# A change to a kernel

A Trainium2 kernel in raw Bass. Each change is traced through the code before it is run; then its result is given, and at the end why.

## The inputs

From the reference program:

~~~python
D_MODEL = 1024
BATCH = 1
SEQ = 1024
DEPTH = 1
D_MIX = D_MODEL
HEAD_DIM = 64
N_Q_HEADS = 8
N_KV_HEADS = 2
Q_PER_KV = N_Q_HEADS // N_KV_HEADS
D_ATTN = N_Q_HEADS * HEAD_DIM
D_CONV = D_MIX - D_ATTN
CONV_WIDTH = 31
WINDOW = 128
BLOCK = 128
N_BUCKETS = 32
MAX_EXACT = N_BUCKETS // 2
MAX_DISTANCE = 128
D_FF = int(math.ceil(8 * D_MODEL / 3 / 256) * 256)
EPS = 1e-6
D_Q = N_Q_HEADS * HEAD_DIM
D_KV = N_KV_HEADS * HEAD_DIM
D_IN = D_Q + 2 * D_KV + 2 * D_CONV
CHUNK = 64
Q_BLOCK = 128
MEM_LEN = 256
MLA_HEADS = 4
MLA_Q_RANK = 256
MLA_KV_RANK = 128
MLA_NOPE = 64
MLA_ROPE = 32
MLA_V = 128
ROPE_THETA = 10000.0
FOX_HEADS = 4
FOX_DIM = 64
CHK_HEADS = 4
CHK_DIM = 64
CHK_LEFT = 8
BAND = (CHK_LEFT + 1) * CHUNK
REL_MAX = 128
REL_SIZE = (CHUNK - 1) + REL_MAX + 1
A_WIDTH = MLA_HEADS * MLA_V
B_WIDTH = FOX_HEADS * FOX_DIM
C_WIDTH = CHK_HEADS * CHK_DIM
MIX_WIDTH = A_WIDTH + B_WIDTH + C_WIDTH
IN_WIDTH = sum(IN_SIZES)
CROSS_HEADS = 4
CROSS_DIM = 128
def setup_inputs(seed=0):
    out = dict(first_inputs(seed))
    for name, value in second_inputs(seed + 1).items():
        if name != "x":
            out[name + "_2"] = value
    return out
def setup_inputs(seed=0):
    import zlib
    import numpy as np
    out = dict(_drawn_inputs(seed))
    spreads = {}
    factors = {'attn_sinks': 8.0,
     'q_norm_2': 6.653,
     'norm_cross_2': 8.0,
     'norm_mem_2': 8.0,
     'norm_ffn_2': 2.757}
    for name, (base, spread) in spreads.items():
        noise = np.random.default_rng([zlib.crc32(name.encode()), seed]).standard_normal(out[name].shape)
        drawn = base * np.exp(spread * noise) if base else spread * noise
        out[name] = jnp.asarray(drawn.astype(out[name].dtype))
    for name, factor in factors.items():
        out[name] = (out[name] * factor).astype(out[name].dtype)
    return out
~~~

## The kernel

This version passes the check below. Parts that the changes do not touch are left out, as marked.

~~~python
import math
from contextlib import ExitStack
import numpy as np
import concourse.bass as bass
from concourse import mybir
F32 = mybir.dt.float32
F32R = mybir.dt.float32r
ACT = mybir.ActivationFunctionType
ALU = mybir.AluOpType
AX = mybir.AxisListType
S = 1024
D = 1024
NT = 8
# ... lines 14 to 19 left out
KB = 1024
RT = D ** -0.5
RING = 5
SCRATCH = 1024
class Signal:
    def __init__(self, port, sem, step=1):
        self.port, self.sem, self.step, self.n, self.at = port, sem, step, 0, {}
    def up(self, key):
        self.n += self.step
        self.at[key] = self.n
        if self.port is not None:
            self.port.newest = (self, key)
        return self.sem, self.step
# ... lines 33 to 41 left out
    def wait_ge(self, signal, key):
        if self.counting:
            return
        value = signal.at[key]
        if self.met.get(signal.sem.name, 0) < value:
            self.met[signal.sem.name] = value
            self.e.wait_ge(signal.sem, value)
# ... lines 49 to 54 left out
def constants():
    ident = np.eye(128, dtype=np.float32)
# ... lines 57 to 80 left out
def weight_chunks(I, t2):
    plan, first = [], {}
    def cols(w, c0, nk=8, n=128):
        src = w[:, c0:c0 + n].rearrange("(k p) c -> p k c", p=128)
        plan.append((nk * n, [(lambda s: s[:, 0:nk * n].rearrange("p (k c) -> p k c", k=nk), src)]))
    def rows(w, ks, ranges):
        width = sum(b - a for a, b in ranges)
# ... lines 88 to 113 left out
        first[name] = len(plan)
# ... lines 115 to 158 left out
        src = I["w_uq_2"][0][k * 128:(k + 1) * 128, :].rearrange("p (h c) -> p h c", h=4)
        for a, b, at in ((0, 96, 0), (80, 96, 96), (64, 80, 112)):
# ... lines 161 to 188 left out
def build(nc, ctx, I, out_dram):
    BASE = 16512
    off = {"stage": BASE, "wh": BASE + 8 * KB, "wl": BASE + (8 + 4 * RING) * KB}
# ... lines 192 to 197 left out
    def sb(name, shape, at, dt=F32):
        return nc.alloc_sbuf_tensor_at(name, shape, dt, offset=at)
    def big(name, shape, kb, dt=F32):
        return sb(name, shape, off["big"] + int(kb * KB), dt)
    P = ctx.enter_context(nc.psum_tensor("P", [128, 8, 512], F32))
    PF = P[:, :, :].rearrange("p b n -> p (b n)")
    stage = [sb(f"stage{i}", [128, 1024], off["stage"] + 4 * KB * i) for i in range(2)]
    WH = [sb(f"wh{i}", [128, 1024], off["wh"] + 4 * KB * i, F32R) for i in range(RING)]
    WL = [sb(f"wl{i}", [128, 1024], off["wl"] + 4 * KB * i, F32R) for i in range(RING)]
    WS = [sb(f"ws{i}", [128, 1024], off["wl"] + 4 * KB * i) for i in range(RING)]
    stage += [sb("stage2", [128, 1024], off["sg"]), big("stage3", [128, 1024], 72)]
    AH = sb("ah", [128, 8, 1024], off["ah"], F32R)
    AL = sb("al", [128, 8, 1024], off["al"], F32R)
    SG = [sb(f"sg{i}", [128, 512], off["sg"] + 2 * KB * i) for i in range(2)]
    at = off["small"]
# ... lines 213 to 217 left out
    ident, nhalf, epsc, sinks, nsink = (smalls[n] for n in ("ident", "nhalf", "epsc", "sinks", "nsink"))
    stats, causal, fbias = smalls["stats"], smalls["causal"], smalls["fbias"]
    ra = smalls["ra"][:, :].rearrange("p (a b) -> p a b", a=2)
    PE, AC, DV, PL = Port(), Port(), Port(), Port()
    SP = Port()
    engines = (PE, AC, DV, PL)
    def signal(port, name, step=1):
# ... lines 225 to 227 left out
    mm, tp, sc, pv = (signal(PE, "pe_" + n) for n in ("products", "transposes", "scores", "values"))
    wh, ah, cp, ex, sq, gl = (signal(AC, "act_" + n) for n in (
# ... lines 230 to 259 left out
    def col(at, n=1):
# ... lines 261 to 263 left out
    plan, first = weight_chunks(I, t2_dram)
# ... lines 265 to 309 left out
        for before in ring_before[user]:
# ... lines 311 to 333 left out
        before = slot_before[n]
# ... lines 335 to 342 left out
    def load_to(c):
        e = SP.e
        while loaded[0] < min(c + 1, len(plan)):
# ... lines 346 to 351 left out
            for dst, src in plan[n][1]:
                e.dma_start(dst(stage[place(n)]), src).then_inc(*l_stage[place(n)].up(n))
            loaded[0] += 1
    def send_to(c):
        e = AC.e
        while sent[0] < min(c + 1, len(plan)):
            n = sent[0]
            if in_sevens(n)[0] is None and in_downs(n)[0] is None:
                AC.wait_ge(l_stage[place(n)], n)
                ring_free(AC, (None, n))
                e.activation(WH[n % RING][:, 0:plan[n][0]], stage[place(n)][:, 0:plan[n][0]], ACT.Copy).then_inc(*wh.up(n))
# ... lines 363 to 392 left out
    def transposes(src, n, key, banks, ready):
        e = PE.e
        for g in range(0, n, 4):
            b, w = banks[g // 4], min(4, n - g)
            claim(b, al, (key, g))
            PE.wait_ge(l_const, "ident")
# ... lines 399 to 402 left out
    def transposed_hi(n, key, banks, t, k0, free=()):
        e = AC.e
        for g in range(0, n, 4):
# ... lines 406 to 409 left out
            e.activation(AH[:, k0 + g:k0 + g + w, 128 * t:128 * t + 128],
                         P[:, b, 0:128 * w].rearrange("p (k c) -> p k c", k=w), ACT.Copy).then_inc(*ah.up((key, g)))
    def transposed_lo(n, key, banks, t, k0):
        e = DV.e
        for g in range(0, n, 4):
            b, w = banks[g // 4], min(4, n - g)
            DV.wait_ge(ah, (key, g))
# ... lines 417 to 423 left out
    def columns_group(key, i, th, c, b, freed, rows, nk=8, last=1):
        claim(b, *freed)
        PE.wait_ge(*lows(c))
        wait_rows(PE, rows)
        W, w = WH[c % RING], WL[c % RING]
# ... lines 429 to 434 left out
    def columns_part(key, i, th, c, b, freed, rows, ks):
        if ks[0] == 0:
            claim(b, *freed)
            PE.wait_ge(*lows(c))
            wait_rows(PE, rows)
        W, w = WH[c % RING], WL[c % RING]
# ... lines 441 to 467 left out
    class Pass:
# ... lines 469 to 553 left out
        def freed(self, t):
# ... lines 555 to 595 left out
        kk, at = {"B11": (k, 0), "B21": (4 + k, 0), "B22": (4 + k, 512), "T1": (k, 512)}[op]
        return AH[:, kk, at:at + 512], AL[:, kk, at:at + 512]
    class PairedPass(Pass):
# ... lines 599 to 617 left out
        def bank(self, b):
# ... lines 619 to 635 left out
        def turn_act(self, u, banks):
            AC.wait_ge(mm, (self.name, 1, u))
            for i, op in enumerate(("B11", "B21")):
                AC.wait_ge(tp, ((self.name, u), 4 * i))
                AC.e.activation(self.whole(op, u), self.bank(banks[i]), ACT.Copy).then_inc(*cp.up((self.name, op, u)))
            for i, op in enumerate(("B11", "B21")):
                AC.wait_ge(cp, (self.name, op, u))
                AC.e.activation(self.part(op, u)[0], self.whole(op, u), ACT.Copy).then_inc(
                    *ah.up(((self.name, u), 4 * i)))
        def turn_dve(self, u, banks):
            for i, op in enumerate(("B11", "B21")):
                hi, lo = self.part(op, u)
                DV.wait_ge(ah, ((self.name, u), 4 * i))
                DV.e.tensor_tensor(lo, self.whole(op, u), hi.bitcast(F32), ALU.subtract).then_inc(
                    *al.up(((self.name, u), 4 * i)))
        def late_act(self, u):
            AC.wait_ge(tp, ((self.name, u + 4), 4))
            AC.wait_ge(mm, (self.name, 1, u + 4))
            AC.e.activation(self.part("B22", u)[0], self.bank(self.late_banks(u)[1]), ACT.Copy).then_inc(
                *ah.up((self.name, "B22", u)))
        def late_dve(self, u):
# ... lines 657 to 662 left out
            DV.wait_ge(ah, (self.name, "B22", u))
# ... lines 664 to 675 left out
        def upper_act(self, op, u):
# ... lines 677 to 681 left out
            AC.e.activation(self.part(op, u)[0], self.whole(op, u), ACT.Copy).then_inc(*ah.up((self.name, op, u)))
        def lower_dve(self, op, u):
            hi, lo = self.part(op, u)
            DV.wait_ge(ah, (self.name, op, u))
# ... lines 686 to 693 left out
    def rows_pe(ps, base, orders, slot, ready, last_turn=None):
# ... lines 695 to 783 left out
    def input_loads():
# ... lines 785 to 789 left out
        e.dma_start(ident[:, :], I["c_ident"]).then_inc(*l_const.up("ident"))
# ... lines 791 to 855 left out
    def u_units(c):
        base = first["u"] + 2 * c
        for th in range(2):
            for i in range(2):
                freed = (gl, ("u", c, th)) if i == 0 else (ev, ("u", c, th))
# ... lines 861 to 919 left out
    def one_tap(c, w, a, b):
        e = DV.e
        src, dst = hp[:, c, w + a:w + b], acc[:, c, a:b]
        key = (c, w) if b - a == 1024 else (c, w, a)
        if w == 0:
# ... lines 925 to 930 left out
            e.tensor_scalar(dst, src, cwt[:, c, 0:1], cwt[:, c, 31:32], ALU.mult, ALU.add).then_inc(*tap.up(key))
        else:
            DV.wait_ge(tap, last_tap[c])
            e.scalar_tensor_tensor(dst, src, cwt[:, c, w:w + 1], dst, ALU.mult, ALU.add).then_inc(*tap.up(key))
# ... lines 935 to 938 left out
    def mixer1_act():
# ... lines 940 to 986 left out
        for i, name in enumerate(KVQ):
# ... lines 988 to 991 left out
            if name == "q0":
                for g in range(2):
                    AC.wait_ge(tp, ("v1", g))
                    e.activation(v1[:, 4 * g:4 * g + 4, :], P[:, 2 + g, :].rearrange("p (t d) -> p t d", t=4),
                                 ACT.Copy).then_inc(*cp.up(("v1", g)))
# ... lines 997 to 1063 left out
    memx = [sb(f"memx{i}", [128, 1024], off["ah"] + (24 + 4 * i) * KB) for i in range(2)]
# ... lines 1065 to 1095 left out
        at = 128 + 48 * (n % 3)
        return [col(at + 8 * i, 8) for i in range(6)]
    def conv_cols(tb):
        at = 280 + 10 * (tb % 4)
# ... lines 1100 to 1113 left out
    def swa_pe():
        e = PE.e
        def scores(i):
            n, g = swa[i]
            W, b = swa_width(i), i % 2
# ... lines 1119 to 1127 left out
        def turns(i):
            W, b = swa_width(i), 3 + i % 2
            nb = W // 128
            claim(b, *((ev if swa_on_dve(i) else cp), ("swa_pt", i)))
            PE.wait_ge(ex, ("swa", i))
# ... lines 1133 to 1137 left out
        def values(i):
# ... lines 1139 to 1151 left out
            ins.then_inc(*pv.up(("swa", i)))
# ... lines 1153 to 1168 left out
        def mem_key(m):
# ... lines 1170 to 1173 left out
            W, w = WH[c % RING], WL[c % RING]
# ... lines 1175 to 1216 left out
    def swa_act():
        e = AC.e
        def turned(i):
            if not swa_on_dve(i):
                AC.wait_ge(tp, ("swa", i))
                if i >= 2:
                    AC.wait_ge(pv, ("swa", i - 2))
                out, in_ = swa_pt_view(i)
                e.activation(out, in_, ACT.Copy).then_inc(*cp.up(("swa_pt", i)))
        def exps(i):
            n, g = swa[i]
            W, s = swa_width(i), s1[i % 3]
# ... lines 1229 to 1233 left out
            ins.then_inc(*ex.up(("swa", i)))
            if g == 3:
                AC.wait_ge(sm, ("swa_es", n))
                e.activation(esum, es, ACT.Exp).then_inc(*ex.up(("swa_es", n)))
        for i in range(N1 + 3):
# ... lines 1239 to 1246 left out
            for tb in conv_step(i):
                AC.wait_ge(tp, ("yc", tb))
                e.activation(yc1[tb][:, :], P[:, SWA_BANK["yc", tb], :], ACT.Copy).then_inc(*cp.up(("yc", tb)))
# ... lines 1250 to 1256 left out
            if 8 <= i <= 11:
# ... lines 1258 to 1260 left out
                e.activation(MH[:, 4 * g:4 * g + 4, 128 * k:128 * k + 128],
                             P[:, SWA_BANK["mem", k, g], :].rearrange("p (k c) -> p k c", k=4), ACT.Copy).then_inc(*ah.up(("mem", k, g)))
            if 13 <= i <= 16:
                m = i - 13
                AC.wait_ge(mm, ("xk", m))
                e.activation(xk_out[:, m, :], P[:, SWA_BANK["xk", m], 0:256], ACT.Copy).then_inc(*cp.up(("xk", m)))
            if i in (18, 20):
                t = (i - 18) // 2
                AC.wait_ge(mm, ("xv", t))
                e.activation(xv_out[:, t, :], P[:, SWA_BANK["xv", t], :], ACT.Copy).then_inc(*cp.up(("xv", t)))
# ... lines 1271 to 1274 left out
    def swa_dve():
        e = DV.e
        def turned(i):
            if swa_on_dve(i):
                DV.wait_ge(tp, ("swa", i))
                DV.wait_ge(pv, ("swa", i - 2))
                out, in_ = swa_pt_view(i)
                e.tensor_copy(out, in_).then_inc(*ev.up(("swa_pt", i)))
        def outputs(n):
            rsum, esum = swa_rows(n)[0:2]
            den, rden = swa_rows(n)[4:6]
            DV.wait_ge(ex, ("swa", 4 * n + 3))
            DV.wait_ge(ex, ("swa_es", n))
# ... lines 1288 to 1291 left out
            DV.wait_ge(pv, ("swa", 4 * n + 3))
# ... lines 1293 to 1297 left out
        def maxima(i):
            n, g = swa[i]
            W, b, s = swa_width(i), i % 2, s1[i % 3]
# ... lines 1301 to 1331 left out
        for i in range(N1 + 3):
# ... lines 1333 to 1336 left out
            if 9 <= i <= 12:
                k, g = (i - 9) // 2, (i - 9) % 2
                DV.wait_ge(ah, ("mem", k, g))
# ... lines 1340 to 1390 left out
    def z_act(th, c):
# ... lines 1392 to 1400 left out
        AC.e.activation(ZH[:, c, cs], ZS[c][:, :], ACT.Copy).then_inc(*ah.up(("z", th, c)))
    def z_dve(th, c):
        cs = slice(512 * th, 512 * th + 512)
        DV.wait_ge(ah, ("z", th, c))
# ... lines 1405 to 1433 left out
    def pw_act():
        e = AC.e
        for th in range(2):
            for m in range(4):
                AC.wait_ge(mm, ("pw", th, m))
                AC.wait_ge(l_kv, "all")
                e.activation(AH[:, 4 + m, 512 * th:512 * th + 512], P[:, PW_BANKS[th][m], :], ACT.Copy).then_inc(
# ... lines 1441 to 1448 left out
    def pw_dve():
        e = DV.e
        for th in range(2):
            for m in range(4):
                cs = slice(512 * th, 512 * th + 512)
                DV.wait_ge(ah, ("pw", th, m))
# ... lines 1455 to 1465 left out
    def stored(port, name):
        for i in range(2):
            port.wait_ge(l_h[i], (name, (2 if name == "ffn1" else 6) + i))
# ... lines 1469 to 1485 left out
    class DownPass(Pass):
# ... lines 1487 to 1517 left out
        def square(self, t, key, cs, s):
            self.junk_free(AC, t)
            AC.e.activation(self.xn_of(t)[:, cs], CR[t][:, cs], ACT.Square, scale=RT, accum_out=s).then_inc(
                *sq.up((self.name, key, t)))
# ... lines 1522 to 1730 left out
    ES = {u: sb(f"es{i}", [128, 512], off["extra"] + 2 * KB * i) for i, u in enumerate(EARLY_SUMS)}
    ES[2, "S2"] = ES[0, "S2"]
    class Ffn:
# ... lines 1734 to 1794 left out
        def freed(self, m, op):
# ... lines 1796 to 1873 left out
        def upper(self, u):
# ... lines 1875 to 1883 left out
            AC.e.activation(hi, src, ACT.Copy).then_inc(*wh.up((self.name, (m, op))))
# ... lines 1885 to 1887 left out
        def copy(self, m):
# ... lines 1889 to 1893 left out
            AC.e.activation(self.block(m, "C22" if m >= 2 else "C12"), P[:, self.banks(m)[0], :], ACT.Copy).then_inc(
                *cp.up((self.name, m, "A11")))
        def copy_last(self, m):
            AC.wait_ge(mm, (self.name, (m, "S4")))
            AC.e.activation(SB[:, 2 + m, :], P[:, self.banks(m)[3], :], ACT.Copy).then_inc(*cp.up((self.name, m, "S4")))
        def silu(self, m, b):
            dst = self.block(m, b)
# ... lines 1901 to 1908 left out
            AC.e.activation(dst, src, ACT.Silu).then_inc(*gl.up((self.name, m, b)))
# ... lines 1910 to 1916 left out
        def act(self):
# ... lines 1918 to 1966 left out
            for u in range(4, len(DOWN) - 1):
# ... lines 1968 to 1970 left out
                if u == DOWN_AT["S1", HF - 1] + LEAD:
                    for key, op, at in (("P1", "A11", 0), ("P5", "S1", 512)):
                        for j in range(4):
                            AC.wait_ge(mm, (self.name, op, j))
                            AC.e.activation(CR[j if op == "A11" else 4 + j][:, at:at + 512],
                                            P[:, self.down_bank(op, j), :], ACT.Copy).then_inc(
# ... lines 1977 to 2013 left out
        def down_upper(self, u):
# ... lines 2015 to 2022 left out
            AC.e.activation(self.rows_place(u)[0], RF[b][:, :], ACT.Copy).then_inc(*ah.up((self.name, "split", u)))
# ... lines 2024 to 2031 left out
            AC.e.activation(self.weight_place(u)[0], self.weight_whole(u), ACT.Copy).then_inc(
# ... lines 2033 to 2062 left out
        def sums(self, m, op):
# ... lines 2064 to 2066 left out
            def times(b, src):
# ... lines 2068 to 2073 left out
                dst = self.block(m, b)
                e.tensor_tensor(dst, x if src is None else src, self.block(m - 1, b), ALU.mult).then_inc(
# ... lines 2076 to 2202 left out
        def down_lower(self, u):
            self.weight_sum(u + 1)
            hi, lo = self.rows_place(u)
            DV.wait_ge(ah, (self.name, "split", u))
# ... lines 2207 to 2212 left out
        def down_dve(self):
# ... lines 2214 to 2220 left out
            def bank(op, j):
# ... lines 2222 to 2369 left out
    ffn1 = Ffn("ffn1", out_pass, ffn1_pass)
    ffn2 = Ffn("ffn2", co_pass, final_pass)
    def head_rows(i):
        at = 326 + 8 * (i % 4)
        return col(at, 4), col(at + 4, 4)
    def head_cols(x):
        at = 358 + 2 * (x % 4)
# ... lines 2377 to 2380 left out
    def turn_bank(key):
        turn_at[key] = 4 + turn_n[0] % 2
        turn_n[0] += 1
# ... lines 2384 to 2389 stand in the diff
        def pt(self, x, g, w):
            return self.turned[x % 2][:, g:g + w, :]
        def at(self, x):
            return x // 4, x % 4
        def view(self, x):
            a, b = self.width(x // 4)
            W, p = b - a, self.pairs[x % len(self.pairs)][0]
            if self.kind == "chunk" and W > 512:
                return W, W // 2, P[:, p:p + 2, 0:W // 2]
# ... lines 2399 to 2404 stand in the diff
            for it in range(self.n + 3):
                if it < self.n:
                    i, h = self.at(it)
                    (W, size, _), a, p = self.view(it), self.width(i)[0], self.pairs[it % len(self.pairs)]
                    claim(p[0], freed, (self.kind, it))
                    if W > 512:
                        claim(p[1], freed, (self.kind, it))
                    self.inputs_ready(PE, it)
                    for w in range(0, W, size):
                        n = min(size, W - w)
                        keys = self.k(h, a + w, a + w + n)
                        for y, part in enumerate(keys):
# ... lines 2417 to 2424 stand in the diff
                        claim(b, ev if self.turns_by_dve(x, g) else cp, (self.kind, "pt", x, g))
# ... lines 2426 to 2435 stand in the diff
                        claim(b, ev, (self.kind, "o", i))
                    for g in range(0, nb, 4):
                        PE.wait_ge(ev if self.turns_by_dve(x, g) else cp, (self.kind, "pt", x, g))
                    for kb in range(nb):
                        ins = e.matmul(P[:, b, self.dv * h:self.dv * h + self.dv], self.pt(x, kb, 1)[:, 0, :],
                                       self.v(h, k0 + kb), start=kb == 0, stop=kb == nb - 1)
                    ins.then_inc(*pv.up((self.kind, x)))
# ... lines 2443 to 2451 left out
        def before_last_turn(self):
            pass
        def filling_act(self, it):
            pass
        def copy_turned(self, port, x):
            nb = self.view(x)[0] // 128
            for g in range(0, nb, 4):
                if (port is DV) != bool(self.turns_by_dve(x, g)):
                    continue
                w = min(4, nb - g)
                port.wait_ge(tp, (self.kind, x, g))
                if x >= 2:
                    port.wait_ge(pv, (self.kind, x - 2))
                dst = self.pt(x, g, w)
                src = P[:, turn_at[(self.kind, x, g)], 0:128 * w].rearrange("p (k c) -> p k c", c=128)
                if port is DV:
                    port.e.tensor_copy(dst, src).then_inc(*ev.up((self.kind, "pt", x, g)))
                else:
                    port.e.activation(dst, src, ACT.Copy).then_inc(*cp.up((self.kind, "pt", x, g)))
        def last_turn(self, x):
            return tp, (self.kind, x, 4 * ((self.view(x)[0] // 128 - 1) // 4))
        def act(self):
            e = AC.e
# ... lines 2475 to 2493 stand in the diff
            for it in range(self.n + 3, self.n + 6):
                self.later_act(it)
            AC.ends(self.kind)
        def square(self, i):
            s, n = group_cols(i)[0], self.nh * self.dv
            AC.wait_ge(ev, (self.kind, "o", i))
            if i >= 2:
                AC.wait_ge(rs, (self.kind, i - 2))
            AC.e.activation(self.junk(i), self.outs[i % len(self.outs)][:, :], ACT.Square, scale=n ** -0.5,
                            accum_out=s).then_inc(*sq.up((self.kind, i)))
        def dve(self):
# ... lines 2505 to 2522 stand in the diff
                                    rden.unsqueeze(2).to_broadcast([128, self.nh, self.dv]),
                                    ALU.mult).then_inc(*ev.up((self.kind, "o", i)))
# ... lines 2525 to 2530 left out
        def turned_dve(self, it):
            pass
# ... lines 2533 to 2535 left out
        def maximum(self, x):
            W, _, src = self.view(x)
            DV.wait_ge(sc, (self.kind, x))
            self.mask(x, W, src)
# ... lines 2540 to 2547 stand in the diff
            DV.e.tensor_scalar(nm, m, -1.0, None, ALU.mult).then_inc(*sm.up((self.kind, "nm", x)))
# ... lines 2549 to 2555 left out
        def scaled(self, i, dst, g):
            DV.wait_ge(rs, (self.kind, i))
            DV.wait_ge(l_gout, "all")
            DV.e.scalar_tensor_tensor(dst, self.outs[i % len(self.outs)][:, :], group_cols(i)[2], g, ALU.mult,
                                      ALU.mult).then_inc(*xn.up((self.kind, i)))
    cv = big("cv", [128, 8, 256], 0)
# ... lines 2562 to 2565 left out
    b2 = big("b2", [128, 4, 640], 40)
    yc = big("yc", [128, 8, 256], 62.5)
    gout = sb("gout", [128, 1024], off["sg"])
    fqs = big("fqs", [128, 4, 1024], 70.5, F32R)
    fk1 = big("fk1", [128, 4, 1024], 16, F32R)
    fk2 = [sb(f"fk2_{i}", [128, 1024], off["extra"] + 4 * KB * i, F32R) for i in range(3)] + [big("fk2_3", [128, 1024], 4, F32R)]
    fb = sb("fb", [128, 4, 1024], off["al"])
    CH = big("ch", [128, 3, 1024], 32, F32R)
    CL = big("cl", [128, 3, 1024], 44, F32R)
    kpe = big("kpe", [128, 1024], 0)
# ... lines 2576 to 2583 stand in the diff
            for p in range(8):
                c, ii = base + p // per, p % per
                PE.wait_ge(*lows(c))
                ins = mm3(P[:, b, 0:width], AH[:, p, 128 * t:128 * t + 128], AL[:, p, 128 * t:128 * t + 128],
                          WH[c % RING][:, width * ii:width * ii + width], WL[c % RING][:, width * ii:width * ii + width],
                          p == 0, p == 7)
            ins.then_inc(*mm.up((key, t)))
            if between:
# ... lines 2592 to 2599 stand in the diff
        after(SP, "cq")
        stored(SP, "ffn1")
# ... lines 2602 to 2604 left out
        skewed_load(b2, sk2, 4, 768, 640, l_b2)
        load_to(first["fv"] + 2)
    def chunk_in_pe():
        for th in (1, 0):
            for i, (key, m) in enumerate(CHUNK_BANKS):
                columns_group(key, m, th, first["chunk"] + i, chunk_bank(key, m, th), (al, (key, m, th)),
                              rows_of("ffn1", th), last=0)
                if th:
                    for t in ffn1_pass.turns_behind[i]:
# ... lines 2614 to 2620 stand in the diff
        c = first["chunk"]
        def queries(m, th):
            AC.wait_ge(mm, ("cq", m, th))
            after(AC, "ffn1")
            for s_ in range(2):
                ins = e.activation(cqs[64 * s_:64 * s_ + 64, 2 * m + s_, 512 * th:512 * th + 512],
                                   P[64 * s_:64 * s_ + 64, chunk_bank("cq", m, th), :], ACT.Copy, scale=0.125)
            ins.then_inc(*ah.up(("cq", m, th)))
        def keys(m, th):
            AC.wait_ge(mm, ("ck", m, th))
            after(AC, "cq")
            stored(AC, "ffn1")
            for s_ in range(2):
                for o_ in range(2):
                    ins = e.activation(ck1[64 * o_:64 * o_ + 64, 2 * m + s_, 512 * th:512 * th + 512],
                                       P[64 * s_:64 * s_ + 64, chunk_bank("ck", m, th), :], ACT.Copy)
            ins.then_inc(*ah.up(("ck", m, th)))
# ... lines 2638 to 2650 left out
        queries(1, 0)
        keys(0, 0)
# ... lines 2653 to 2661 stand in the diff
        def queries(m, th):
            DV.wait_ge(ah, ("cq", m, th))
            after(DV, "ffn1")
# ... lines 2665 to 2670 left out
        def keys(m, th):
            DV.wait_ge(ah, ("ck", m, th))
# ... lines 2673 to 2689 left out
        e.memset(b2[0:64, :, 576:640], NEG)
        e.memset(b2[64:128, :, 0:64], NEG).then_inc(*zf.up("b2"))
        DV.ends("chunk_in")
    def chunk_in_pool():
        low_to(first["chunk"] + 3)
        PL.ends("cq")
        low_to(first["chunk"] + 8)
# ... lines 2697 to 2703 stand in the diff
        def width(self, i):
            return max(0, 128 * i - 512), 128 * i + 128
        def q(self, h, i):
            return cqs[:, h, 128 * i:128 * i + 128]
        def k(self, h, a, b):
            return [ck1[:, h, a:b], ck2[:, h, a:b]]
# ... lines 2710 to 2717 stand in the diff
                for th in range(2):
                    port.wait_ge(al, ("cq", m, th))
                    port.wait_ge(al, ("ck", m, th))
        def began(self, port):
# ... lines 2722 to 2728 stand in the diff
            DV.wait_ge(zf, "b2")
            self.biased_maximum(x, src, dst, bias)
        def junk(self, i):
            return yc[:, i, :]
        def out_free(self, i):
# ... lines 2734 to 2745 stand in the diff
                if i < 2:
                    low_to(self.sends[3 + 3 * i])
                self.roots(i)
            PL.ends(self.kind)
    chunked = Chunked()
# ... lines 2751 to 2760 left out
        at = 378 + 6 * (t % 4)
# ... lines 2762 to 2769 left out
    def fox_queries_act(m, th):
        AC.wait_ge(mm, ("fq", m, th))
        for s_ in range(2):
            ins = AC.e.activation(fqs[64 * s_:64 * s_ + 64, 2 * m + s_, 512 * th:512 * th + 512],
                                  P[64 * s_:64 * s_ + 64, fqk_bank("fq", m, th), :], ACT.Copy, scale=0.125)
        ins.then_inc(*ah.up(("fq", m, th)))
    def fox_keys_act(m, th, s_):
        AC.wait_ge(mm, ("fk", m, th))
        for o_ in range(2):
            ins = AC.e.activation(fk1[64 * o_:64 * o_ + 64, 2 * m + s_, 512 * th:512 * th + 512],
                                  P[64 * s_:64 * s_ + 64, fqk_bank("fk", m, th), :], ACT.Copy)
        ins.then_inc(*ah.up(("fk", m, th, s_)))
    def fox_queries_dve(m, th):
        cs = slice(512 * th, 512 * th + 512)
        DV.wait_ge(ah, ("fq", m, th))
# ... lines 2785 to 2789 left out
    def fox_keys_dve(m, th, s_):
        cs = slice(512 * th, 512 * th + 512)
        DV.wait_ge(ah, ("fk", m, th, 1))
# ... lines 2793 to 2797 left out
    def fox_later_pe(j, ks):
        name, m = FOX_LATER[j]
        columns_part(name, m, 1, fqk_piece(name, m), fqk_bank(name, m, 1),
                     (al, (name, m, 1) if name == "fq" else (name, m, 1, 1)), rows_of("ffn1", 1), ks)
    def narrow_sp():
# ... lines 2803 to 2811 left out
        e.dma_start(f_dram, fl[:, :]).then_inc(*l_fb.up("rows"))
        load_to(first["uq"] + 1)
        SP.wait_ge(l_fb, "rows")
        for th in range(2):
# ... lines 2816 to 2818 left out
            for h in range(4):
                e.dma_start(fb[:, h, 512 * th:512 * th + 512],
# ... lines 2821 to 2859 left out
    def narrow_act():
        e = AC.e
        after(AC, "chunk")
        def turned(t):
            b, cs = narrow_turn_bank(t), slice(128 * t, 128 * t + 128)
            AC.wait_ge(tp, ("nar", t))
            e.activation(CH[:, :, cs], P[:, b, 0:384].rearrange("p (k c) -> p k c", k=3), ACT.Copy).then_inc(
                *ah.up(("nar", t)))
            e.activation(kpe[64:96, cs], P[64:96, b, 384:512], ACT.Copy)
            e.activation(fl[0:4, cs], P[0:4, b, 384:512], ACT.Copy).then_inc(*cp.up(("nar", t)))
# ... lines 2870 to 2882 left out
        e.activation(z1[:, :], z1[:, :], ACT.Exp, scale=-1.0).then_inc(*ex.up("z"))
        AC.wait_ge(ex, "z")
        e.activation(z1[:, :], z1[:, :], ACT.Ln, bias=1.0).then_inc(*ex.up("ln"))
        send_to(first["fqk"] + 2)
        for t in range(NT):
            AC.wait_ge(mm, ("fv", t))
            e.activation(fv[:, t, :], P[:, fv_bank(t), 0:256], ACT.Copy).then_inc(*cp.up(("fv", t)))
# ... lines 2890 to 2898 left out
    def narrow_dve():
# ... lines 2900 to 2904 left out
        def turned(t):
            b, cs = narrow_turn_bank(t), slice(128 * t, 128 * t + 128)
            DV.wait_ge(ah, ("nar", t))
# ... lines 2908 to 2939 left out
        DV.wait_ge(ex, "ln")
# ... lines 2941 to 2959 left out
        low_to(first["uq"])
        PL.ends("fqk")
# ... lines 2962 to 2976 stand in the diff
            return fqs[:, h, 128 * i:128 * i + 128]
        def k(self, h, a, b):
            return [fk1[:, h, a:b], fk2[h][:, a:b]]
        def v(self, h, kb):
            return fv[:, kb, 64 * h:64 * h + 64]
# ... lines 2982 to 2990 left out
        def maximum(self, x):
            W, _, src = self.view(x)
            DV.wait_ge(l_nar, "all")
            DV.wait_ge(sc, (self.kind, x))
            DV.e.tensor_tensor(src[:, W - 128:W], src[:, W - 128:W], causal[:, :], ALU.add).then_inc(
# ... lines 2996 to 3002 stand in the diff
        def filling_pe(self, it):
            if it < 9:
                fox_later_pe(1 + it // 3, range(3 * (it % 3), min(8, 3 * (it % 3) + 3)))
        def filling_act(self, it):
            if it == 3:
                fox_queries_act(1, 1)
            if it in (6, 7, 9, 10):
                fox_keys_act(it // 3 - 2, 1, it % 3)
# ... lines 3011 to 3013 left out
            if it in (7, 8, 10, 11):
                fox_keys_dve((it - 1) // 3 - 2, 1, (it - 1) % 3)
# ... lines 3016 to 3025 stand in the diff
        def turn_args(self, who, i):
            n = who.nh * who.dv // 128
            if who is chunked:
                return n, ("chunk", i), (6 + i % 2,)
            return n, (self.kind, i), (6 + i % 2,)
        def later_pe(self, it):
            self.filling_pe(it)
            who, i = self.turn_key(it)
            if who:
                n, key, banks = self.turn_args(who, i)
                src = yc[:, i, :] if who is chunked else self.outs[i % 2]
                transposes(src, n, key, banks, (xn, (who.kind, i)))
        def later_act(self, it):
            who, i = self.turn_key(it)
            if who:
# ... lines 3041 to 3048 stand in the diff
            who, i = self.turn_key(it)
            if who:
                n, key, banks = self.turn_args(who, i)
                transposed_lo(n, key, banks, i, 6 if who is chunked else self.k0)
# ... lines 3053 to 3058 left out
    fox = Fox()
# ... lines 3060 to 3065 left out
    def mla_sp():
        SP.wait_ge(sc, ("fox", 4 * NT - 1))
# ... lines 3068 to 3109 left out
    def mla_copy_act(name, x, th):
        src = P[:, mla_bank(name, x, th), :]
        key, cs = ((name, x) if name == "mv" else (name, x, th)), slice(512 * th, 512 * th + 512)
        AC.wait_ge(mm, key)
        if name == "mq":
            ins = AC.e.activation(mq[0:64, x, cs], src[0:64, :], ACT.Copy, scale=MS)
        elif name == "mk":
            ins = AC.e.activation(mk[0:64, x, cs], src[0:64, :], ACT.Copy)
        else:
            ins = AC.e.activation(mv_[:, x, :], src, ACT.Copy)
        ins.then_inc(*cp.up(key))
    def mla_in_act():
        after(AC, "fox")
# ... lines 3123 to 3140 left out
    def mla_in_dve():
        after(DV, "fox")
# ... lines 3143 to 3157 left out
        PL.wait_ge(ro, (3, 0))
    class Latent(Fox):
# ... lines 3160 to 3169 stand in the diff
            return mq[0:96, h, 128 * i:128 * i + 128]
        def k(self, h, a, b):
            return [mk[0:96, h, a:b]]
        def v(self, h, kb):
            return mv_[:, kb, 128 * h:128 * h + 128]
        def inputs_ready(self, port, it):
            if it < 4:
# ... lines 3177 to 3183 stand in the diff
                port.wait_ge(ev, ("mk_pe", 3, 1))
                port.wait_ge(cp, ("mk", 3, 1))
# ... lines 3186 to 3193 left out
        def filling_act(self, it):
            if 1 <= it <= len(MLA_LATER):
                name, x = MLA_LATER[it - 1]
                mla_copy_act(name, x, 1)
# ... lines 3198 to 3225 left out
        def mask(self, x, W, src):
            DV.e.memset(src[0:64, W - 64:W], NEG).then_inc(*zf.up(("mla", x)))
# ... lines 3228 to 3253 left out
    def xq_act():
        e = AC.e
        c = first["xq"]
        def queries(m, th):
            AC.wait_ge(mm, ("xq", m, th))
            after(AC, "wo")
            e.activation(xq[:, m, 512 * th:512 * th + 512], P[:, xq_bank(m, th), :], ACT.Copy,
# ... lines 3261 to 3280 left out
    def xq_pool():
        low_to(first["co"] + 1)
# ... lines 3283 to 3291 stand in the diff
        sends = {3: first["co"] + 2, 6: first["co"] + 3}
        def width(self, i):
# ... lines 3294 to 3298 left out
        def v(self, h, kb):
            return xv[:, kb, 128 * h:128 * h + 128]
# ... lines 3301 to 3308 left out
        def square(self, i):
            pass
        def mask(self, x, W, src):
            pass
# ... lines 3313 to 3322 left out
        def later_dve(self, it):
            pass
# ... lines 3325 to 3332 left out
    def tensor_program():
# ... lines 3334 to 3338 left out
        ffn1.pe()
        chunk_in_pe()
        chunked.pe()
        narrow_pe()
        fox.pe()
# ... lines 3344 to 3352 left out
    def scalar_program():
# ... lines 3354 to 3356 left out
        rows_act(out_pass, first["out"], 8, ffn1.first_units_act)
        ffn1.act()
        chunk_in_act()
        chunked.act()
        narrow_act()
        fox.act()
# ... lines 3363 to 3428 left out
    for port, program in programs:
# ... lines 3430 to 3476 left out
~~~

## The check

Each version is built for the chip and then run in the instruction-level simulator with its race detector on. The run must end, and the outputs must be finite and agree with the reference within bounds. A version can fail by a data race, a semaphore race, a deadlock, NaN or inf, wrong values, a read of memory that it has not written, or a refusal by the build. The simulator fills memory that was never written with NaN and refuses most reads of bytes that still belong to an earlier tile.

## Change 1, to the kernel above

~~~diff
--- before.py
+++ after.py
@@ -2384,6 +2384,7 @@
         return turn_at[key]
     class Heads:
         nh = 4
+        deep = 16
         pairs = ((0, 1), (2, 3))
         n = 4 * NT
         biased = False
@@ -2399,6 +2400,23 @@
             return W, 512, PF[:, 512 * p:512 * p + W]
         def turns_by_dve(self, x, g):
             return (x + g // 4) % 2
+        def lag(self, x):
+            return 3 if x < self.deep else 2
+        def turned_at(self, it):
+            return [x for x in (it - 3, it - 2) if 0 <= x < self.n and x + self.lag(x) == it]
+        def ended_at(self, it):
+            for x in self.turned_at(it - 1):
+                if self.at(x)[1] == self.nh - 1:
+                    return self.at(x)[0]
+            return None
+        def places(self, x):
+            return (x % 4,) if x < self.deep else (x % 3,)
+        def prob(self, x):
+            return self.probs[x % (4 if x < self.deep else 3)]
+        def prob_free(self, port, x):
+            earlier = [y for y in range(x) if set(self.places(y)) & set(self.places(x))]
+            if earlier:
+                port.wait_ge(*self.last_turn(earlier[-1]))
         def pe(self):
             e = PE.e
             freed = mx if self.biased else ex
@@ -2417,8 +2435,7 @@
                             ins = e.matmul(P[:, p[w // size], 0:n], self.q(h, i), part, start=y == 0,
                                            stop=y == len(keys) - 1)
                     ins.then_inc(*sc.up((self.kind, it)))
-                if 2 <= it <= self.n + 1:
-                    x = it - 2
+                for x in self.turned_at(it):
                     nb = self.view(x)[0] // 128
                     for g in range(0, nb, 4):
                         b, w = turn_bank((self.kind, x, g)), min(4, nb - g)
@@ -2426,10 +2443,9 @@
                         PE.wait_ge(ex, (self.kind, x))
                         for j in range(w):
                             ins = e.transpose(P[:, b, 128 * j:128 * j + 128],
-                                              self.probs[x % 3][:, 128 * (g + j):128 * (g + j) + 128], ident[:, :])
+                                              self.prob(x)[:, 128 * (g + j):128 * (g + j) + 128], ident[:, :])
                         ins.then_inc(*tp.up((self.kind, x, g)))
-                if it >= 3:
-                    x = it - 3
+                for x in self.turned_at(it - 1):
                     (i, h), nb = self.at(x), self.view(x)[0] // 128
                     b, k0 = 6 + i % 2, self.width(i)[0] // 128
                     if h == 0:
@@ -2475,19 +2491,18 @@
             self.began(AC)
             for it in range(self.n + 3):
                 self.filling_act(it)
-                if 2 <= it <= self.n + 1:
-                    self.copy_turned(AC, it - 2)
+                for x in self.turned_at(it):
+                    self.copy_turned(AC, x)
                 if it < self.n:
                     i, h = self.at(it)
                     W, _, src = self.view(it)
-                    dst = self.probs[it % 3][:, 0:W]
+                    dst = self.prob(it)[:, 0:W]
                     AC.wait_ge(sm, (self.kind, "nm", it))
-                    if it >= 3:
-                        AC.wait_ge(*self.last_turn(it - 3))
+                    self.prob_free(AC, it)
                     e.activation(dst, dst if self.biased else src, ACT.Exp, bias=head_cols(it)[0],
                                  accum_out=head_rows(i)[0][:, h:h + 1]).then_inc(*ex.up((self.kind, it)))
-                if it >= 3 and self.at(it - 3)[1] == self.nh - 1:
-                    self.square(self.at(it - 3)[0])
+                if self.ended_at(it) is not None:
+                    self.square(self.ended_at(it))
                 if it in self.sends:
                     send_to(self.sends[it])
                 self.later_act(it)
@@ -2505,18 +2520,18 @@
             e = DV.e
             self.began(DV)
             for it in range(self.n + 3):
-                if 2 <= it <= self.n + 1:
-                    self.copy_turned(DV, it - 2)
+                for x in self.turned_at(it):
+                    self.copy_turned(DV, x)
                 self.turned_dve(it - 1)
                 if it < self.n:
                     self.maximum(it)
-                if it >= 3 and self.at(it - 3)[1] == self.nh - 1:
-                    i = self.at(it - 3)[0]
+                i = self.ended_at(it)
+                if i is not None:
                     rsum, rden = head_rows(i)
-                    DV.wait_ge(ex, (self.kind, it - 3))
+                    DV.wait_ge(ex, (self.kind, self.nh * i + self.nh - 1))
                     e.reciprocal(rden, rsum).then_inc(*sm.up((self.kind, "rden", i)))
                     DV.wait_ge(sm, (self.kind, "rden", i))
-                    DV.wait_ge(pv, (self.kind, it - 3))
+                    DV.wait_ge(pv, (self.kind, self.nh * i + self.nh - 1))
                     self.out_free(i)
                     e.tensor_tensor(self.outs[i % len(self.outs)][:, :].rearrange("p (h d) -> p h d", h=self.nh),
                                     P[:, 6 + i % 2, 0:self.nh * self.dv].rearrange("p (h d) -> p h d", h=self.nh),
@@ -2540,8 +2555,7 @@
             DV.e.tensor_reduce(head_cols(x)[0], src, AX.X, ALU.max, negate=True).then_inc(*sm.up((self.kind, "nm", x)))
         def biased_maximum(self, x, src, dst, bias):
             nm, m = head_cols(x)
-            if x >= 3:
-                DV.wait_ge(*self.last_turn(x - 3))
+            self.prob_free(DV, x)
             DV.e.tensor_tensor_reduce(out=dst, in0=src, in1=bias, scale=1.0, scalar=NEG, op0=ALU.add, op1=ALU.max,
                                       accum_out=m).then_inc(*mx.up((self.kind, x)))
             DV.wait_ge(mx, (self.kind, x))
@@ -2576,8 +2590,8 @@
     CHUNK_BANKS = {("cq", 0): (1, 0), ("cq", 1): (2, 3), ("ck", 0): (4, 6), ("ck", 1): (5, 7)}
     def chunk_bank(key, m, th):
         return CHUNK_BANKS[key, m][th]
-    def token_group(key, base, per, width, bank, freed, rows, between=None):
-        for t in range(NT):
+    def token_group(key, base, per, width, bank, freed, rows, between=None, tiles=range(NT)):
+        for t in tiles:
             b = bank(t)
             claim(b, freed, (key, t))
             wait_rows(PE, [((rows, t), 0), ((rows, t), 4)])
@@ -2592,8 +2606,12 @@
                 between(t)
         for c in range(base, base + 8 // per):
             chunk_done[c] = (mm, (key, NT - 1))
+    CV_EARLY = 5
     def cv_bank(t):
-        return (6 + t) % 8
+        return (6, 7, 0, 1, 2, 3, 7, 1)[t]
+    def cv_copy_act(t):
+        AC.wait_ge(mm, ("cv", t))
+        AC.e.activation(cv[:, t, :], P[:, cv_bank(t), 0:256], ACT.Copy).then_inc(*cp.up(("cv", t)))
     def chunk_sp():
         e = SP.e
         load_to(first["cv"] + 1)
@@ -2614,7 +2632,7 @@
                         ffn1_pass.turn_pe(*ffn1_pass.last_turns[t])
             if th:
                 PE.ends("cq")
-        token_group("cv", first["cv"], 4, 256, cv_bank, cp, "ffn1")
+        token_group("cv", first["cv"], 4, 256, cv_bank, cp, "ffn1", tiles=range(CV_EARLY))
         PE.ends("chunk_in")
     def chunk_in_act():
         e = AC.e
@@ -2653,9 +2671,8 @@
         send_to(c + 6)
         keys(1, 0)
         send_to(c + 8)
-        for t in range(NT):
-            AC.wait_ge(mm, ("cv", t))
-            e.activation(cv[:, t, :], P[:, cv_bank(t), 0:256], ACT.Copy).then_inc(*cp.up(("cv", t)))
+        for t in range(CV_EARLY):
+            cv_copy_act(t)
         AC.ends("chunk_in")
     def chunk_in_dve():
         e = DV.e
@@ -2697,7 +2714,8 @@
         PL.ends("chunk_in")
     class Chunked(Heads):
         kind, dv, biased = "chunk", 64, True
-        probs = [big(f"s2_{i}", [128, 640], 50 + 2.5 * i) for i in range(3)]
+        probs = [big(f"s2_{i}", [128, 640], 50 + 2.5 * i) for i in range(3)] + [
+            sb("s2_3", [128, 512], off["extra"] + 12 * KB)]
         turned = [big(f"pt2_{i}", [128, 5, 128], 57.5 + 2.5 * i) for i in range(2)]
         outs = [big("o2", [128, 256], 86.5)]
         sends = {3: first["narrow"] + 3, 6: first["fv"]}
@@ -2710,8 +2728,8 @@
         def v(self, h, kb):
             return cv[:, kb, 64 * h:64 * h + 64]
         def inputs_ready(self, port, it):
-            if it == 3:
-                port.wait_ge(cp, ("cv", NT - 1))
+            if it in (4, 8):
+                port.wait_ge(cp, ("cv", CV_EARLY - 1 if it == 4 else NT - 1))
             if it:
                 return
             for m in range(2):
@@ -2722,7 +2740,7 @@
             after(port, "chunk_in")
         def maximum(self, x):
             W, _, src = self.view(x)
-            dst, bias = self.probs[x % 3][:, 0:W], b2[:, x % 4, 640 - W:640]
+            dst, bias = self.prob(x)[:, 0:W], b2[:, x % 4, 640 - W:640]
             if W > 512:
                 dst, bias = (v_.rearrange("p (a n) -> p a n", a=2) for v_ in (dst, bias))
             DV.wait_ge(sc, (self.kind, x))
@@ -2734,12 +2752,16 @@
             if i >= 1:
                 DV.wait_ge(xn, ("chunk", i - 1))
         def later_pe(self, it):
-            pass
+            if CV_EARLY + it < NT:
+                token_group("cv", first["cv"], 4, 256, cv_bank, cp, "ffn1", tiles=(CV_EARLY + it,))
+        def filling_act(self, it):
+            if CV_EARLY <= CV_EARLY + it - 1 < NT:
+                cv_copy_act(CV_EARLY + it - 1)
         def later_act(self, it):
             pass
         def later_dve(self, it):
-            if it >= 7 and it % 4 == 3:
-                i = (it - 7) // 4
+            i = self.ended_at(it - 1)
+            if i is not None:
                 self.scaled(i, yc[:, i, :], gout[:, 768:1024])
         def pool(self):
             for i in range(NT):
@@ -2962,15 +2984,21 @@
     class Fox(Heads):
         kind, dv, biased = "fox", 64, True
         probs = [sb(f"p3_{i}", [128, 1024], off["ah"] + 4 * KB * i) for i in range(3)]
+        narrow_probs = [sb(f"p3n_{i}", [128, 512], off["ah"] + 4 * KB * i) for i in range(3)] + [big("p3n_3", [128, 512], 56)]
         turned = [[sb(f"pt3_0{i}", [128, 4, 128], off["ah"] + 12 * KB + 2 * KB * i) for i in range(2)],
                   [sb("pt3_10", [128, 4, 128], off["extra"] + 12 * KB), big("pt3_11", [128, 4, 128], 56)]]
         outs = [big(f"o3_{i}", [128, 256], 58 + i) for i in range(2)]
         squares = [big(f"sq3_{i}", [128, 256], 60 + i) for i in range(2)]
         sends = {1: first["uq"] + 1, 5: first["wo"], 12: first["wo"] + 1, 17: first["wo"] + 2}
+        narrow_places = ((0, 0), (1, 0), (2, 0), (3, 0))
         gain = (512, 768)
         k0 = 4
         def pt(self, x, g, w):
             return self.turned[x % 2][g // 4][:, g % 4:g % 4 + w, :]
+        def places(self, x):
+            return (self.narrow_places[x % 4],) if x < self.deep else ((x % 3, 0), (x % 3, 1))
+        def prob(self, x):
+            return self.narrow_probs[x % 4] if x < self.deep else self.probs[x % 3]
         def width(self, i):
             return 0, 128 * i + 128
         def q(self, h, i):
@@ -2996,7 +3024,7 @@
                 *ev.up((self.kind, "mask", x)))
             DV.wait_ge(ev, (self.kind, "mask", x))
             DV.wait_ge(l_fb, (1 if W > 512 else 0, 3))
-            self.biased_maximum(x, src, self.probs[x % 3][:, 0:W], fb[:, x % 4, 0:W])
+            self.biased_maximum(x, src, self.prob(x)[:, 0:W], fb[:, x % 4, 0:W])
         def before_last_turn(self):
             for h in range(3):
                 mla_queries_pe(h, 0)
@@ -3016,10 +3044,11 @@
         def junk(self, i):
             return self.squares[i % 2][:, :]
         def turn_key(self, it):
-            if it >= 9 and it % 4 == 1 and (it - 9) // 4 < NT:
-                return self, (it - 9) // 4
-            if self.kind == "fox" and (it == 0 or it > 0 and it % 4 == 3) and (it + 1) // 4 < NT:
-                return chunked, (it + 1) // 4
+            i = self.ended_at(it - 3)
+            if i is not None:
+                return self, i
+            if self.kind == "fox" and it % 4 == 0 and it // 4 < NT:
+                return chunked, it // 4
             return None, 0
         def turns_by_dve(self, x, g):
             return x >= 16 and (x + g // 4) % 2
@@ -3041,8 +3070,8 @@
                 n, key, banks = self.turn_args(who, i)
                 transposed_hi(n, key, banks, i, 6 if who is chunked else self.k0)
         def later_dve(self, it):
-            if it >= 7 and it % 4 == 3 and (it - 7) // 4 < NT:
-                i = (it - 7) // 4
+            i = self.ended_at(it - 1)
+            if i is not None:
                 self.scaled(i, self.outs[i % 2][:, :], gout[:, self.gain[0]:self.gain[1]])
         def turned_dve(self, it):
             self.filling_dve(it)
@@ -3160,10 +3189,12 @@
         kind, dv, biased = "mla", 128, False
         maximum, turns_by_dve, before_last_turn = Heads.maximum, Heads.turns_by_dve, Heads.before_last_turn
         probs = [sb(f"p4_{i}", [128, 1024], off["extra"] + 4 * KB * i) for i in range(3)]
+        narrow_probs = [sb(f"p4n_{i}", [128, 512], off["extra"] + kb * KB) for i, kb in enumerate((0, 4, 8, 2))]
         turned = [[big(f"pt4_{i}{g}", [128, 4, 128], (24, 32)[g] + 2 * i) for g in range(2)] for i in range(2)]
         outs = [sb("o4_0", [128, 512], off["extra"] + 12 * KB), sb("o4_1", [128, 512], off["sg"] + 2 * KB)]
         squares = [sb("sq4_0", [128, 512], off["al"] + 2 * KB), big("sq4_1", [128, 512], 52)]
         sends = {13: first["wo"] + 3, 16: first["wo"] + 4}
+        narrow_places = ((0, 0), (1, 0), (2, 0), (0, 1))
         gain = (0, 512)
         k0 = 0
         def q(self, h, i):
@@ -3177,7 +3208,7 @@
                 port.wait_ge(ro, (it, 0))
                 port.wait_ge(ev, ("mk_pe", it, 0))
                 port.wait_ge(cp, ("mk", it, 0))
-            if it == 3:
+            if it == 4:
                 port.wait_ge(cp, ("mv", 3))
             if it == 16:
                 port.wait_ge(ro, (3, 1))
@@ -3283,9 +3314,10 @@
         PL.ends("xq")
     class Cross(Fox):
         kind, dv, biased = "cross", 128, False
+        deep = 0
         pairs = ((0,), (1,), (2,), (3,))
         pt, maximum, turns_by_dve, before_last_turn = Heads.pt, Heads.maximum, Heads.turns_by_dve, Heads.before_last_turn
-        filling_act = Heads.filling_act
+        filling_act, places, prob = Heads.filling_act, Heads.places, Heads.prob
         probs = [big(f"p5_{i}", [128, 256], i) for i in range(3)]
         turned = [big(f"pt5_{i}", [128, 2, 128], 3 + i) for i in range(2)]
         outs = [big(f"o5_{i}", [128, 512], 6 + 2 * i) for i in range(2)]
~~~

### Trace

**Step 1. Hunks, in order.**
- `Heads`: `deep = 16`, `lag`, `turned_at`, `ended_at`, `places`, `prob` and `prob_free` are new.
- `pe`: transposes run for `turned_at(it)`, values for `turned_at(it - 1)`. Turn banks 4/5 and output banks 6/7 are touched.
- `act`, `dve`, `biased_maximum`: the same schedule, with waits on `tp` through `prob_free`.
- `token_group` takes `tiles`. `cv_bank` becomes (6,7,0,1,2,3,7,1). Tiles 5..7 move into the chunk phase.
- `Chunked`: fourth probability tile `s2_3` at extra+12K, cv waits at it 4 and 8.
- `Fox`: `narrow_probs`, fourth at big 56, and new `turn_key` steps. `Latent`: fourth at extra+2K, `mv` wait moved to 4. `Cross`: `deep = 0`, with `Heads.places` and `Heads.prob`.

**Step 2. The schedule.** For x < 16 the lag is 3, so turns come at it = x+3 and values at x+4. For x ≥ 16 they come at x+2 and x+3. First trip: x=0 turned at 3, values at 4. Middle: `turned_at(18)` gives [15, 16] and `turned_at(17)` gives [14]. Last: x=31 turned at 33, values at 34, inside `range(n+3)`. Every x appears exactly once. `ended_at` gives i=0 at 7, i=3 at 19, i=4 at 22, i=7 at 34.

**Step 3. Can the double turn at it=18 lock up?** PE issues 15 g0, 16 g0 and 16 g4 on two alternating banks, so 16 g4 needs the copy of 15. That copy waits `tp` 15 and `pv` 13, and values 13 ran at step 17. In chunk DVE makes the copy, in fox ACT does. The copy of 16 g0 waits `pv` 14, which PE reaches after 16 g4, and 16 g4 needs only the copy of 15. Step 19 turns 17 into banks whose copies belong to step 18, then takes values 15 and 16. The order has no cycle.

**Step 4. Probability slots.** For x in 4..15 `prob_free` waits on the last turn of x-4, made at PE step x-1. At the change, x=16 uses slot 1 and waits 13; 17 uses slot 2 and waits 14; 18 uses slot 0 and waits 12; 19 waits 16. Slot 3 keeps x=15 untouched. Width at i=3 is 512 in chunk, fox and mla, so 512-column tiles fit. In mla, place (0,1) is the upper half of `p4_0`. x=18 claims (0,0) and (0,1), so `earlier[-1]` is 15, and PE issued the transposes of 12 earlier on the same in-order engine. The slots hold.

**Step 5. Does DVE overwrite `head_cols` early?** Columns repeat at x%4. In the biased heads score banks are freed by `mx`, so that handover alone does not prove that the exp of x-4 is done. The removed wait was on x-3. The new one is `tp` of x-4, and PE waits `ex` of x-4 before transposing. At 16 the wait is 13, at 17 it is 14, and 18 needs ex 14, already covered by 17's wait. At 19 the wait is 16. For mla, `sc` of x follows `ex` of x-2. The line `self.prob_free(DV, x)` stands ahead of the accumulator write, which closes this.

**Step 6. Late cv tiles.** Tile 5 goes to bank 3 at it 0, tile 6 to bank 7 at it 1, tile 7 to bank 1 at it 2. Narrow scores use banks 0 and 2, turns use 4 and 5. Bank 7's prior owner is cv 1 and its next is chunk i=1 values at it 8. Bank 1's prior owner is cv 3 and its next is x=16. Every one passes through `claim`, although its body is left out. ACT copies 5, 6, 7 at it 1, 2, 3, each behind `mm`, and PE produced them one step earlier.

First reads: values at it 4 follow the wait on cv 4, and values at it 8 and after follow cv 7. Tile 5 is first needed at i=5. No unwritten read appears.

**Step 7. Can the weight ring overwrite cv weights while tiles 5..7 still need them?** `chunk_done` is set to `(mm, (key, NT - 1))` by each partial call, so it names tile 7. `send_to(c + 8)` in the chunk-in phase reuses the slot of c+3, with four column chunks c..c+3 first and RING 5. Going by `load_to(first["cv"] + 1)` and those counts, cv sits at c+4 and c+5. Its first slot is asked for by `sends[3]` at ACT step 3, after PE step 2, and its second by `sends[6]` at ACT step 6. This neither races nor deadlocks. The helpers' bodies are left out.

**Step 8. Fox output turns.** Chunk turns are now at it 0,4,...,28; fox turns at 10,14,18,22,25,29,33,37. None coincide, and 37 lies inside the tail `range(n+3, n+6)`. Banks: fox 0 values use bank 6 at 4..7, chunk 2 takes bank 6 at 8, fox 0 turns there at 10, fox 2 values at 12..15. Fox 3 values use bank 7 at 16..19, chunk 5 at 20, fox 3 turn at 22, fox 5 values at 23. Fox 4 values use bank 6 at 19..22, chunk 6 at 24, fox 4 turn at 25, fox 6 values at 27. No accumulation group is cut in two. Among these turns chunk 4 is the first to write AH columns from 512 up, at it 16, after `fox_later_pe` ends at it 8.

**Step 9. New bytes.** `s2_3` is 2 KB at extra+12K, where `pt3_10` and `o4_0` already fit. The chunk phase starts `after(port, "chunk_in")`, and fox comes later.

`p3n_3` covers big 56..58. `CL` ends at 56 and `o3_0` starts at 58. It shares bytes with `pt3_11`, first written for (17, g4). That copy waits `tp` of 17, and PE transposed 15 before it in order. The first three narrow tiles touch only the lower 2 KB of each 4 KB row of AH, so the upper halves read by `fox_later_pe` stay whole.

`p4n_3` at extra+2K lies in old `fk2_0`, whose reads end with fox. Whether an unprinted tensor lives there early in mla, or at 56 early in fox, cannot be seen.

**Step 10. Remaining waits.** `square` at ACT step `ended_at` waits the DVE output, which waits `pv` from the same PE step. For i=0 that is step 7 on all three, and PE's transposes at 7 need only ex 4. The rden wait names exp 4i+3 directly. Chunk `later_dve` reaches i=7 at it 35, as before. The mla `mv` wait at 4 precedes values x=0 at 4. Cross with `deep = 0` yields x+2 and x+3, identical to the old numbers. Its unbiased exp on three slots waits x-3 as before.

**Step 11. PSUM hazards.** Late cv groups start with their own `start` in banks that nobody reads at that time. The Trainium skill's PSUM page says collisions go by bank and quadrant; each bank that PE takes again here goes through a claim, and ACT and DVE reach a bank behind their own waits (such as `mm`, `tp`, `sc`, `pv`, `ah`, `sm`), so no two engines meet there.

**Step 12. Weighing.** No fault was found in the printed lines. The riskiest new access is the DVE write of probability slot and statistic columns for x=16..19 across the change from four slots to three, closed by `port.wait_ge(*self.last_turn(earlier[-1]))`. What remains is hidden placements around big 56 and extra+2K and the banks of the filling work. The forecast is a pass.

Verdict before the run: it passes the check (chance of passing: 82 in 100).

### Result

The version passed the check.

## Why change 1 passed

A near version read memory that it had not written, or went out of bounds:

~~~text
RuntimeError: Attempt to read data for sbuf tensor ah_68 (id: 25) accessed memory that's potentially conflicting with
  - p3n_3_240 (line 199, 
~~~

From that version to this one:

~~~diff
--- before.py
+++ after.py
@@ -2985,5 +2985,5 @@
         kind, dv, biased = "fox", 64, True
         probs = [sb(f"p3_{i}", [128, 1024], off["ah"] + 4 * KB * i) for i in range(3)]
-        narrow_probs = [sb(f"p3n_{i}", [128, 512], off["ah"] + kb * KB) for i, kb in enumerate((0, 4, 8, 2))]
+        narrow_probs = [sb(f"p3n_{i}", [128, 512], off["ah"] + 4 * KB * i) for i in range(3)] + [big("p3n_3", [128, 512], 56)]
         turned = [[sb(f"pt3_0{i}", [128, 4, 128], off["ah"] + 12 * KB + 2 * KB * i) for i in range(2)],
                   [sb("pt3_10", [128, 4, 128], off["extra"] + 12 * KB), big("pt3_11", [128, 4, 128], 56)]]
@@ -2991,4 +2991,5 @@
         squares = [big(f"sq3_{i}", [128, 256], 60 + i) for i in range(2)]
         sends = {1: first["uq"] + 1, 5: first["wo"], 12: first["wo"] + 1, 17: first["wo"] + 2}
+        narrow_places = ((0, 0), (1, 0), (2, 0), (3, 0))
         gain = (512, 768)
         k0 = 4
@@ -2996,5 +2997,5 @@
             return self.turned[x % 2][g // 4][:, g % 4:g % 4 + w, :]
         def places(self, x):
-            return (((0, 0),), ((1, 0),), ((2, 0),), ((0, 1),))[x % 4] if x < self.deep else ((x % 3, 0), (x % 3, 1))
+            return (self.narrow_places[x % 4],) if x < self.deep else ((x % 3, 0), (x % 3, 1))
         def prob(self, x):
             return self.narrow_probs[x % 4] if x < self.deep else self.probs[x % 3]
@@ -3194,4 +3195,5 @@
         squares = [sb("sq4_0", [128, 512], off["al"] + 2 * KB), big("sq4_1", [128, 512], 52)]
         sends = {13: first["wo"] + 3, 16: first["wo"] + 4}
+        narrow_places = ((0, 0), (1, 0), (2, 0), (0, 1))
         gain = (0, 512)
         k0 = 0
~~~

The place most likely to break is the fourth narrow probability tile in `Fox`. While fox runs, `fox_later_pe` still reads `AH` for `rows_of("ffn1", 1)`, the token half 512..1023. Calls run at `it` 0 to 8 and take k = 0, 1, 2 at `it` 0, 3 and 6.

The passing version keeps its three `ah` tiles at `4 * KB * i` with 512 fp32 columns, so each covers only the lower 2 KB of an `AH` row (tokens 0..511). The fourth is `big("p3n_3", [128, 512], 56)`, after `CL` (44 + 12 = 56) and before `o3_0` at 58. Its overlap with `pt3_11` is first used for x = 17, g = 4; that copy waits for `tp` of 17, which PE issues after transposing 15.

The near version put the fourth tile at `off["ah"] + 2 * KB`, which is `AH[:, 0, 512:1024]`. `biased_maximum` writes `prob(3)` at step 3, 128 columns wide, and x = 7 writes 256. PE still reads k = 0 of that half at steps 3 and 6. The message names exactly this overlap: a read of `ah_68` against `p3n_3_240`. The likely pair is a `fox_later_pe` product and the x = 3 tile. The deciding rule comes from the code's offsets and the message: the bytes must not be taken while `AH` still has reads ahead.

On a chip. No chip run of this version is shown, and a pass in the simulator leaves that open.

The trace in hindsight. The forecast was right. Step 9 decided it: the first three tiles touch "only the lower 2 KB of each 4 KB row of AH", and `big` 56 is free until x = 17. Step 8 adds that `fox_later_pe` ends at it 8. Steps 6, 7 and 11 rested on left-out bodies (`claim`, `ring_free`); step 7 also inferred where cv sits in the ring. The pass settles, for the simulator, step 9's doubt about unprinted tensors at `big` 56 and extra+2K. Step 12 ranked the slot change at x = 16..19 above the `AH` placement that the near version shows to be fragile.

To carry over. When a probability tile is placed inside an older tensor to deepen a pipeline, work out which rows and token half of that tensor deferred products still read, and at which steps, before choosing the offset.
